# A change to a kernel

A Trainium2 kernel in Tile for eight cores. Each change is traced through the code before it is run; then its result is given, and at the end why.

## The inputs

From the reference program:

~~~python
D_MODEL = 1024
BATCH = 1
SEQ = 1024
DEPTH = 1
MEM_LEN = 256
POOL_WIDTH = 512
POOL_GROUPS = 4
POOL_GROUP_DIM = POOL_WIDTH // POOL_GROUPS
POOL_WINDOWS = (2, 4, 8, 16)
MEM_HEADS = 4
MEM_HEAD_DIM = 128
MEM_WIDTH = MEM_HEADS * MEM_HEAD_DIM
RWKV_HEAD_DIM = 64
RWKV_WIDTH = D_MODEL
RWKV_HEADS = RWKV_WIDTH // RWKV_HEAD_DIM
DECAY_LORA = 64
ICLR_LORA = 64
VRES_LORA = 32
GATE_LORA = 128
RWKV_COLS = 3 * RWKV_WIDTH + DECAY_LORA + ICLR_LORA + GATE_LORA
N_BRANCH = 3
OFF_Q = POOL_WIDTH
OFF_RWKV = OFF_Q + MEM_WIDTH
OFF_GATE = OFF_RWKV + RWKV_COLS
IN_COLS = OFF_GATE + N_BRANCH * D_MODEL
D_FF = 2816
CONV_WIDTH = 3
NORM_EPS = 1e-6
LNX_EPS = 64e-5
L2_EPS = 1e-12
kernel_name = "hybrid_pool_rwkv7_memxattn_convffn"
~~~

The reference program's inputs, by name, type and shape, before any split over the cores:

~~~text
x: bfloat16 [1, 1024, 1024]
mem: bfloat16 [1, 256, 1024]
mem_norm: bfloat16 [1024]
norm_mix_pre: bfloat16 [1, 1024]
norm_mix_post: bfloat16 [1, 1024]
w_in: bfloat16 [1, 1024, 7424]
mu_shift: bfloat16 [1, 3328]
pool_w: bfloat16 [1, 4, 128, 128]
pool_b: bfloat16 [1, 512]
pool_scale: bfloat16 [1, 512]
w_proj_pool: bfloat16 [1, 512, 1024]
w_mem_kv: bfloat16 [1, 1024, 1024]
w_proj_mem: bfloat16 [1, 512, 1024]
w0: bfloat16 [1, 1024]
w_up_decay: bfloat16 [1, 64, 1024]
a0: bfloat16 [1, 1024]
w_up_a: bfloat16 [1, 64, 1024]
w_up_g: bfloat16 [1, 128, 1024]
k_k: bfloat16 [1, 1024]
k_a: bfloat16 [1, 1024]
r_k: bfloat16 [1, 16, 64]
ln_x_w: bfloat16 [1, 1024]
ln_x_b: bfloat16 [1, 1024]
v0: bfloat16 [0, 1024]
w_down_v: bfloat16 [0, 1024, 32]
w_up_v: bfloat16 [0, 32, 1024]
w_proj_rwkv: bfloat16 [1, 1024, 1024]
gate_b: bfloat16 [1, 3, 1024]
w_o: bfloat16 [1, 1024, 1024]
norm_ffn_pre: bfloat16 [1, 1024]
norm_ffn_post: bfloat16 [1, 1024]
w_ffn_up: bfloat16 [1, 1024, 5632]
conv_w: bfloat16 [1, 3, 5632]
conv_b: bfloat16 [1, 5632]
w_ffn_down: bfloat16 [1, 2816, 1024]
~~~

## The kernel

This version passes the check below. Parts that the changes do not touch are left out, as marked.

~~~python
import concourse.bass as bass
import concourse.tile as tile
from concourse import mybir
from concourse.replica_groups import PhysicalAddress, get_dma_mask_from_physical, logical_to_physical_core_id
from concourse.kernels.custom_comms.mesh import tile_mesh_allgather_device, tile_mesh_alltoall_device
BF = mybir.dt.bfloat16
F32 = mybir.dt.float32
I32 = mybir.dt.int32
U8 = mybir.dt.uint8
AL = mybir.AluOpType
AF = mybir.ActivationFunctionType
AX = mybir.AxisListType
# ... lines 13 to 37 left out
def kernel(tc: tile.TileContext, ins: dict, outs: list) -> None:
    nc = tc.nc
    mm = nc.tensor.matmul
    V = nc.vector
    A = nc.scalar
    G = nc.gpsimd
    cst = tc.alloc_tile_pool(name="cst", bufs=1)
    mnp = tc.alloc_tile_pool(name="mnp", bufs=1)
    psp = tc.alloc_tile_pool(name="psp", bufs=1, space=bass.MemoryType.PSUM)
    OFFS = dict(hA=0, hB=9216, wr=18432, wl=30720, wq=49472, wp=57664, mem=65856, wkv=69952)
    o_ = 34816
    for n_, sz in (("kva", 4096), ("vm", 2048), ("pr", 2048), ("prT", 2048), ("qT", 1024), ("kvo", 512), ("mn", 2048)):
        OFFS[n_] = o_
# ... lines 51 to 53 left out
    for n_, sz in (("mT", 4096), ("hp", 2368), ("zp", 2368), ("ic", 2080), ("s2", 2368), ("s4", 1792), ("pool_t", 1056)):
        OFFS[n_] = o_
        o_ += sz
    assert o_ <= 88384, o_
    OFFS["s8"] = OFFS["mT"]
    OFFS["s16"] = OFFS["mT"] + 1216
    OFFS.update(wpr=49472, wo=33088, wpp=0, wpm=8192)
# ... lines 61 to 65 left out
    for n_, sz in (("AR", 4096), ("Arb", 2048), ("Ark", 2048), ("MT", 2048), ("RP", 2048),
                   ("vtok", 2048), ("btok", 2048), ("ktok", 2048), ("SS", 2176), ("Bt", 2048), ("ke", 2048), ("Kt", 2048), ("GT", 2048),
                   ("X0", 2048), ("XT0", 2048), ("TPa", 2048), ("TPb", 2048), ("Aak", 2048), ("wdec", 256), ("wgu", 256), ("WC", 64)):
        OFFS[n_] = nb
        nb += sz
    RE = nb
    OFFS.update({"zr0": SL[0], "zr1": SL[1], "zr2": SL[2], "zr3": SL[3], "zr4": SL[4], "lor": SL[5], "sgd": SL[6],
# ... lines 73 to 75 left out
                 "t1_0": FS[0], "t1_1": SL[7], "t1_2": OFFS["vtok"], "t1_3": OFFS["Arb"], "t1_4": FS[2]})
    o_ = (RE + 63) // 64 * 64
    TG = o_
    for n_, sz in (("tgs", 6272), ("tgr", 6272), ("m0", 2112)):
        OFFS[n_] = o_
        o_ += sz
    OFFS["lz"] = OFFS["tgr"] + 2304
    OFFS["yo"] = SL[0]
    UPO = [16384, 24576, 65856, 74048, OFFS["Bt"], OFFS["X0"]] + [RB + 8192 * i for i in range(5)]
    WDO = [RB + 40960 + 4096 * i for i in range(5)] + [49472 + 4096 * i for i in range(4)] + [16384, 20480]
    assert WDO[4] + 4096 <= OFFS["Bt"], (WDO[4], OFFS["Bt"])
    o_ = 0
    for n_, sz in (("mg", 2112), ("sqo", 2112), ("og", 2112), ("x1", 2112), ("x1g", 2112), ("h2", 2112)):
        OFFS[n_] = o_
        o_ += sz
    assert o_ <= 65856
    OFFS["ofl"] = OFFS["mg"]
    OFFS["ob"] = OFFS["og"]
    o_ = TG
    for n_, sz in (("act", 5632), ("c0", 3072), ("c1", 3072), ("d0", 1024)):
        OFFS[n_] = o_
        o_ += sz
    OFFS["d1"] = o_
    o_ += 1024
    def T(name, shape, dt, off=None, **kw):
        return mnp.tile(list(shape), dt, name=name, offset=OFFS[name] if off is None else off, **kw)
    nb_ = {"d": 0, "s": 0, "g": 0}
    def big(name, dt=F32):
        nb_["d"] ^= 1
        return psp.tile([128, 1024], dt, name=name, offset=4096 * nb_["d"])
    def one(name):
        nb_["s"] ^= 1
        return psp.tile([128, 512], F32, name=name, offset=2048 * (4 + nb_["s"]))
    def side(name, shape=(128, 512), dt=F32, tag=None):
        if tag is None:
            nb_["g"] ^= 1
            tag = "tg"[nb_["g"]]
        return psp.tile(list(shape), dt, name=name, offset=2048 * (6 if tag == "g" else 7))
# ... lines 114 to 145 left out
    def wdma(out, in_, after=None):
# ... lines 147 to 157 left out
    onesb = cst.tile([128, 128], BF, name="onesb")
    G.memset(onesb[:], 1.0)
    zer = cst.tile([128, 512], BF, name="zer")
    G.memset(zer[:], 0.0)
    G.affine_select(out=ident[:], in_=onesb[:], pattern=[[-1, 128]], compare_op=AL.is_equal, fill=0.0, base=0, channel_multiplier=1)
# ... lines 163 to 175 left out
    epst = cst.tile([128, 1], F32, name="epst")
    G.memset(epst[:], 1e-6)
    m_eq = cst.tile([128, 64], BF, name="m_eq")
    V.tensor_tensor(m_eq[:], coli[:], rowi[:], AL.is_equal)
    def bc8(m):
        return m[:].unsqueeze(1).to_broadcast([128, 8, 64])
    def bc16(m):
        return m[:].unsqueeze(1).to_broadcast([128, 16, 64])
# ... lines 184 to 191 left out
    halfneg = cst.tile([128, 1], F32, name="halfneg")
    G.memset(halfneg[:], -0.5)
    def rstd1(ssum, name, n, eps):
        t = cst.tile([128, 1], F32, name=name)
        G.tensor_scalar(t[:], ssum, 1.0 / n, eps, AL.mult, AL.add)
        G.tensor_tensor(t[:], t[:], halfneg[:], AL.pow)
# ... lines 198 to 200 left out
    def rows(i):
        return slice(64 * i, 64 * i + 64)
    def keepwarm(n, name):
        d_ = one(name)
        for _ in range(n):
            mm(d_[:], zer[:, 0:128], zer[:], start=True, stop=True)
    junk = cst.tile([128, 1024], BF, name="junk")
    ss = cst.tile([128, 16], F32, name="ss")
    rsx = cst.tile([128, 16], F32, name="rsx")
    prm = cst.tile([128, 88], F32, name="prm")
    prg = cst.tile([128, 8], F32, name="prg")
    warm = cst.tile([128, 4], F32, name="warm")
    def table(func):
        A.activation(warm[:, 0:1], onesb[:, 0:1], func)
    table(AF.Abs_reciprocal_sqrt)
    A.activation(junk[:], xo[:], AF.Square, accum_out=ss[:, 8:9])
    A.activation(rsx[:, 8:9], ss[:, 8:9], AF.Abs_reciprocal_sqrt, scale=1.0 / 1024, bias=epst[:])
    keepwarm(7, "wu0")
    pG = side("pG", (128, 1024), BF)
# ... lines 220 to 230 left out
    pcol = cst.tile([128, 2], F32, name="pcol")
# ... lines 232 to 239 left out
    dgx = T("dg8", [128, 128], BF, OFFS["tgr"])
# ... lines 241 to 244 left out
    with tc.collective(replica_groups=ALL, shared_outs=h8 + [lz[:]], sems=5) as cc:
        incs = []
        for kh in range(2):
            px = one(f"px8{kh}")
# ... lines 249 to 251 left out
            for j in range(2):
                ks = slice(4 * kh + 2 * j, 4 * kh + 2 * j + 2)
                V.tensor_tensor(hown[:, ks, :], px[:, 256 * j:256 * j + 256].rearrange("p (k c) -> p k c", k=2),
                                prg[:, ks].unsqueeze(2).to_broadcast([128, 2, 128]), AL.mult)
                incs.append(cc.remote_dma_broadcast_einops(h8[2 * kh + j], hown[:, ks, :].rearrange("p k c -> p (k c)"),
# ... lines 257 to 260 left out
        V.scalar_tensor_tensor(cblk[:], bones[:], -1.0 / 64, ident[:], AL.mult, AL.add)
# ... lines 262 to 287 left out
        plz = side("plz")
# ... lines 289 to 297 left out
    TP += [idfill(f"TP{k}", OFFS["TPa" if k % 2 else "TPb"]) for k in range(1, 3)]
# ... lines 299 to 331 left out
    pA = side("pA", (128, 1024), BF)
    nc.tensor.transpose(pA[:, 0:9], prA[:], ident[0:9, 0:9])
    V.tensor_copy(prm[:, 0:9], pA[:, 0:9])
    prd = cst.tile([128, 48], F32, name="prd")
    V.tensor_scalar(prd[:, 0:5], prm[:, 0:5], -1.0, 1.0, AL.mult, AL.add)
    V.tensor_scalar(prd[:, 5:7], prm[:, 5:7], 0.5, None, AL.mult)
    V.tensor_scalar(prd[:, 7:8], prm[:, 7:8], -1.0, None, AL.mult)
    V.tensor_scalar(prd[:, 8:9], prm[:, 8:9], 0.5, None, AL.mult)
    V.tensor_scalar(prd[:, 9:10], prm[:, 8:9], -0.5, 1.0, AL.mult, AL.add)
    mT = T("mT", [128, 8, 256], BF)
    dmt = [T(f"dm{t}", [128, 128], BF, OFFS["mn"] + 256 * t) for t in range(2)]
# ... lines 343 to 345 left out
    V.tensor_copy(pcol[:, 0:1], ptab[:, bass.ds(pid_v, 1)])
    V.tensor_scalar(pcol[:, 1:2], pcol[:, 0:1], 1.0, None, AL.min)
    for g in range(4):
        V.tensor_scalar(ic[:, g, 0:17], tio[:, 0:17], pcol[:, 0:1], float(2 << g), AL.add, AL.min)
    V.tensor_scalar(ic[:, :, 0:17], ic[:, :, 0:17], 1.0, None, AL.max)
    V.reciprocal(ic[:, :, 0:17], ic[:, :, 0:17])
    table(AF.Tanh)
    HS = [slice(0, 512), slice(512, 1024)]
# ... lines 354 to 376 left out
    for n_, t_ in (("h0", 16.7), ("h1", 18.2), ("h2", 19.7), ("h3", 21.2), ("lz", 23.0), ("d_r", 16.0), ("d_v", 24.9), ("d_g0", 26.8), ("d_par", 27.8),
# ... lines 378 to 384 left out
    xT = cst.tile([128, 8, 130], BF, name="xT")
# ... lines 386 to 389 left out
    op("A", "xTc", .95, ["pxo"], lambda: A.activation(xT[:, :, 2:130], PS["pxo"][:].rearrange("p (k c) -> p k c", k=8), AF.Copy), use=["pxo"])
# ... lines 391 to 405 left out
    for t in (2, 3, 4):
        for i in H2:
            def f(t=t, i=i):
                A.activation(L(T1[t][0], *f1k)[:, HS[i]], PS[f"z{t}{i}"][:], AF.Copy, scale=prd[:, PM[t]:PM[t] + 1])
            op("A", f"t1_{t}{i}", .54, [f"z{t}{i}_6"] + T1[t][1], f, use=[f"z{t}{i}"])
            def f(t=t, i=i):
                z, t1 = L(ZN[t], *bf1k), TL[T1[t][0]]
                mu_ = prm[:, PM[t]:PM[t] + 1]
                o = 512 * i
                V.scalar_tensor_tensor(z[:, o + 1:o + 512], PS[f"z{t}{i}"][:, 0:511], mu_, t1[:, o + 1:o + 512], AL.mult, AL.add)
                if i == 0:
                    V.tensor_copy(z[:, 0:1], t1[:, 0:1])
                else:
                    V.scalar_tensor_tensor(z[:, 512:513], PS[f"z{t}0"][:, 511:512], mu_, t1[:, 512:513], AL.mult, AL.add)
            op("V", f"mix{t}{i}", .70, [f"t1_{t}{i}"] + ([f"z{t}0_6"] if i else []), f, use=[f"z{t}{i}", f"z{t}0"])
    def lmix_ops(t, nm, t1n, zn, deps):
        for i in H2:
            def f(i=i):
                t1 = L(t1n, *f1k)
                A.activation(t1[:, HS[i]].rearrange("p (r c) -> p r c", r=4), lz[:, 4 * i:4 * i + 4, t * 128:t * 128 + 128], AF.Copy, scale=prd[:, t:t + 1])
            op("A", f"{nm}t{i}", .55, ["lz"] + deps, f)
            def f(i=i):
# ... lines 428 to 432 left out
                r0, r1 = 4 * i, 4 * i + 4
                V.scalar_tensor_tensor(z3[:, r0:r1, 1:128], src[:, r0:r1, 0:127], prm[:, t:t + 1], t3[:, r0:r1, 1:128], AL.mult, AL.add)
                s0 = max(r0, 1)
                V.scalar_tensor_tensor(z3[:, s0:r1, 0:1], src[:, s0 - 1:r1 - 1, 127:128], prm[:, t:t + 1], t3[:, s0:r1, 0:1], AL.mult, AL.add)
# ... lines 437 to 440 left out
    for i in H2:
        sl = HS[i]
        def f(sl=sl):
            A.activation(L("lor", *bf1k)[0:64, sl], TL["zr0"][0:64, sl], AF.Tanh)
        op("A", f"lor{i}", .52, [f"lm{i}"], f)
        op("G", f"lorg{i}", .5, [f"lor{i}"], lambda sl=sl: G.tensor_copy(TL["lor"][64:128, sl], TL["zr0"][64:128, sl]))
        op("P", f"pw{i}", .22, [f"lor{i}"], lambda i=i, sl=sl: mm(PS[f"pw{i}"][:], wdec[0:64, :], TL["lor"][0:64, sl], start=True, stop=True), al=F5(f"pw{i}"))
        op("A", f"tw{i}", .57, [f"pw{i}"], lambda i=i, sl=sl: A.activation(L("tw", *f1k)[:, sl], PS[f"pw{i}"][:], AF.Tanh, scale=0.5, bias=prd[:, 5:6]), use=[f"pw{i}"])
        op("G", f"sg{i}", .6, [f"tw{i}"], lambda i=i, sl=sl: G.tensor_scalar(sg65[:, 8 * i:8 * i + 8, 1:65], b8(TL["tw"][:, sl]), 0.5, 0.5, AL.mult, AL.add))
        def f(i=i):
            cum = L("cum", [128, 16, 65], F32)
            fl = lambda t_: t_[:, 8 * i:8 * i + 8].rearrange("p c t -> p (c t)")
            V.tensor_tensor_scan(fl(cum), fl(msk65), fl(sg65), 0.0, AL.mult, AL.add)
        op("V", f"scan{i}", 1.13, [f"sg{i}"], f)
        op("P", f"pa{i}", .22, [f"lorg{i}"], lambda i=i, sl=sl: mm(PS[f"pa{i}"][:], wdec[64:128, :], TL["lor"][64:128, sl], start=True, stop=True), al=F5(f"pa{i}"))
        op("A", f"ta{i}", .57, [f"pa{i}", "lm0", "lm1"], lambda i=i, sl=sl: A.activation(L("ta", *f1k)[:, sl], PS[f"pa{i}"][:], AF.Tanh, scale=0.5, bias=prd[:, 6:7]), use=[f"pa{i}"])
        op("G", f"na{i}", .52, [f"ta{i}"], lambda sl=sl: G.tensor_scalar(L("na", *bf1k)[:, sl], TL["ta"][:, sl], -0.5, -0.5, AL.mult, AL.add))
        op("A", f"sq{i}", .55, [f"mix2{i}"], lambda sl=sl: A.activation(L("sq", *bf1k)[:, sl], TL["zr2"][:, sl], AF.Square, scale=prd[:, 7:8]))
# ... lines 459 to 462 left out
    nkt = [cst.tile([128, 16], F32, name=f"nk{c_}") for c_ in "xyt"]
    def f():
        x, y, t = nkt
        V.tensor_scalar(x[:], PS["pkk"][:, 0:16], 1e-12, None, AL.add)
        V.tensor_scalar(y[:].bitcast(I32), x[:].bitcast(I32), -0.5, float(0x5F3759DF), AL.mult, AL.add)
        for _ in range(2):
            V.tensor_tensor(t[:], y[:], y[:], AL.mult)
            V.scalar_tensor_tensor(t[:], t[:], -0.5, x[:], AL.mult, AL.mult)
            V.scalar_tensor_tensor(y[:], t[:], 1.5, y[:], AL.add, AL.mult)
        V.tensor_copy(L("nkb", [128, 16, 64], BF, OFFS["ke"])[:], y[:].unsqueeze(2).to_broadcast([128, 16, 64]))
# ... lines 473 to 477 left out
    for i in H2:
        sl, cs = HS[i], slice(8 * i, 8 * i + 8)
        op("P", f"pbk{i}", .25, ["nk"], lambda i=i: head_bcast(PS[f"pbk{i}"], TL["nkb"], 4 * i, 4), al=F5(f"pbk{i}"))
        op("A", f"W65{i}", .53, [f"scan{i}"], lambda cs=cs: A.activation(L("W65", [128, 16, 65], BF)[:, cs], TL["cum"][:, cs], AF.Exp, scale=-CDEC))
        op("A", f"Wi{i}", .53, [f"scan{i}"], lambda cs=cs: A.activation(L("Wi", [128, 16, 64], BF)[:, cs], TL["cum"][:, cs, 1:65], AF.Exp, scale=CDEC))
        op("G", f"AR1{i}", 1.04, [f"mix3{i}", f"W65{i}"], lambda sl=sl, cs=cs: G.tensor_tensor(L("AR", [128, 2, 16, 64], BF)[:, 1, cs], b8(TL["zr3"][:, sl]), TL["W65"][:, cs, 1:65], AL.mult))
        op("V", f"kk{i}", .66, [f"mix2{i}", f"pbk{i}"], lambda i=i, sl=sl: V.scalar_tensor_tensor(L("kk", *bf1k)[:, sl], TL["zr2"][:, sl], prd[:, 7:8], PS[f"pbk{i}"][:], AL.mult, AL.mult), use=[f"pbk{i}"])
        op("V", f"b1{i}", .34, [f"kk{i}", f"na{i}"], lambda sl=sl: V.tensor_tensor(L("b1", *bf1k)[:, sl], TL["kk"][:, sl], TL["na"][:, sl], AL.mult))
        op("V", f"AR0{i}", .34, [f"kk{i}", f"W65{i}"], lambda sl=sl, cs=cs: V.tensor_tensor(L("AR", [128, 2, 16, 64], BF)[:, 0, cs], b8(TL["kk"][:, sl]), TL["W65"][:, cs, 0:64], AL.mult))
        op("V", f"Bt{i}", .34, [f"b1{i}", f"Wi{i}"], lambda sl=sl, cs=cs: V.tensor_tensor(L("Bt", [128, 16, 64], BF)[:, cs], b8(TL["b1"][:, sl]), TL["Wi"][:, cs], AL.mult))
        op("V", f"fk{i}", .42, [f"ta{i}", "pkk"], lambda sl=sl: V.tensor_scalar(L("fk", *bf1k)[:, sl], TL["ta"][:, sl], prd[:, 8:9], prd[:, 9:10], AL.mult, AL.add))
        op("V", f"ke{i}", .34, [f"mix2{i}", f"fk{i}", "pbk0", "pbk1"], lambda sl=sl: V.tensor_tensor(L("ke", *bf1k)[:, sl], TL["zr2"][:, sl], TL["fk"][:, sl], AL.mult))
        op("V", f"Kt{i}", .34, [f"ke{i}", f"Wi{i}"], lambda sl=sl, cs=cs: V.tensor_tensor(L("Kt", [128, 16, 64], BF)[:, cs], b8(TL["ke"][:, sl]), TL["Wi"][:, cs], AL.mult))
        op("G", f"rkr{i}", 1.06, ["ke0", "ke1", f"mix3{i}"], lambda sl=sl: G.tensor_tensor(L("rkr", *bf1k)[:, sl], TL["zr3"][:, sl], TL["ke"][:, sl], AL.mult))
    def f():
        WC = TL["WC"] = T("WC", [128, 16], F32)
        A.activation(WC[:], TL["cum"][:, :, 64], AF.Exp, scale=-CDEC)
    op("A", "WC", .11, ["scan0", "scan1"], f)
    cvw = cst.tile([128, 136], F32, name="cvw")
# ... lines 497 to 502 left out
    def f():
        pcv = PS["pcv"]
        V.tensor_copy(prm[:, 9:88], pcv[:, 136:215])
        V.tensor_scalar(prd[:, 24:27], pcv[:, 132:135], 0.5, None, AL.mult)
    op("V", "lp0", .25, ["pcv"], f, use=["pcv"])
    def f():
        V.tensor_copy(cvw[:, 0:132], PS["pcv"][:, 0:132])
        V.tensor_tensor(prd[:, 12:16], prm[:, 12:16], prm[:, 16:20], AL.mult)
        V.tensor_scalar(prd[:, 16:24], prm[:, 28:36], 0.5, None, AL.mult)
        V.tensor_scalar(bonr[:], bones[:], prm[:, 9:10], None, AL.mult)
# ... lines 513 to 517 left out
    for b_ in range(3):
        for i in H2:
            key = f"gt{b_}{i}"
            for s in range(4):
                op("P", f"{key}_{s}", 2 * PEm, ["h0", "h1", "h2", "h3", f"d_g{b_}"] + ([f"{key}_{s - 1}"] if s else []), zcol(0, 3 + b_, i, 2 * s, 2, key),
                   al=F5(key) if s == 0 else None, use=[key])
            op("A", f"tgs{b_}{i}", .57, [f"{key}_3", "lp0"], lambda b_=b_, i=i, key=key: A.activation(
                tgs[:, 4 * i:4 * i + 4, b_, 2:130], PS[key][:].rearrange("p (r c) -> p r c", r=4), AF.Tanh, scale=0.5, bias=prd[:, 24 + b_:25 + b_]), use=[key])
# ... lines 526 to 549 left out
        op("G", f"ArbG{h}", 1.11, [f"Arb{h}"], lambda h=h: G.tensor_tensor(TL["Arb"][:, h], TL["Arb"][:, h], bc8(mb_upe), AL.mult))
# ... lines 551 to 557 left out
        op("V", f"Aak{h}", .6, [f"gK{h}0"], lambda h=h: V.tensor_tensor(L("Aak", hq, BF)[:, h], q8(PS[f"gK{h}0"][:]), bc8(mb_up), AL.mult), use=[f"gK{h}0"])
        op("A", f"Ark{h}", .48, [f"gK{h}1", "mix30", "mix31"], lambda h=h: A.activation(L("Ark", hq, BF)[:, h], q8(PS[f"gK{h}1"][:]), AF.Copy), use=[f"gK{h}1"])
        op("G", f"ArkG{h}", 1.11, [f"Ark{h}"], lambda h=h: G.tensor_tensor(TL["Ark"][:, h], TL["Ark"][:, h], bc8(mb_upe), AL.mult))
# ... lines 561 to 566 left out
    for k in range(1, 6):
        mk = hu(mlev[k][:], k, 0).unsqueeze(1).to_broadcast([128, 8, 32 >> k, 1 << k])
        if k >= 3:
            def f(k=k):
                TP.append(idfill(f"TP{k}", OFFS["TPa" if k % 2 else "TPb"]))
# ... lines 572 to 603 left out
    op("V", "btok", .6, ["ptb", "mix20", "mix21"], lambda: V.tensor_copy(L("btok", *tks)[:], tv("ptb")), use=["ptb"])
    op("P", "ptk", .5, ["Kt0", "Kt1"], lambda: tok_mm("ptk", TL["Kt"]), al=B1("ptk"))
    op("V", "ktok", .6, ["ptk"], lambda: V.tensor_copy(L("ktok", *tks)[:], tv("ptk")), use=["ptk"])
# ... lines 607 to 622 left out
    for u in H2:
        qs = slice(4 * u, 4 * u + 4)
# ... lines 625 to 630 left out
            op("V", f"PQa{h}{u}", .34, [key, "sg0", "sg1"], lambda h=h, qs=qs, key=key: V.tensor_copy(L("PQ", *PQs)[:, h, qs, 0, :], q4(PS[key][:])[:, :, 0, :]), use=[key])
            op("A", f"PQz{h}{u}", .30, [key, "sg0", "sg1"], lambda h=h, qs=qs, key=key: A.activation(L("PQ", *PQs)[:, h, qs, 1, :], q4(PS[key][:])[:, :, 1, :], AF.Copy), use=[key])
        pqa, pqz = [f"PQa{h}{u}" for h in H2], [f"PQz{h}{u}" for h in H2]
        for p in H2:
# ... lines 635 to 638 left out
            def f(p=p, o4=o4, qr=qr, up=up):
                mm(PS["pM" + up][:, 0:256], ident[:], m_eq[:].unsqueeze(1).to_broadcast([128, 4, 64]), start=True, stop=False)
# ... lines 641 to 652 left out
            def f(p=p, qs=qs, up=up, e4=e4):
                WCv = TL["WC"][:].rearrange("p (q a) -> p a q", a=2)
                V.tensor_tensor(L("NW", hq, F32)[:, p, qs, :], e4("pN" + up), WCv[:, p, qs].unsqueeze(2).to_broadcast([128, 4, 64]), AL.mult)
# ... lines 656 to 671 left out
    op("V", "S0", .1, ["NW00"], lambda: V.tensor_copy(L("SS", [128, 17, 64], BF)[:, 1, :], TL["NW"][:, 0, 0, :]))
    for c in range(1, 16):
        q, p = divmod(c, 2)
        u = c // 8
        if c < 15:
# ... lines 677 to 680 left out
            op("V", f"S{c}", .2, [f"pS{c}", f"NW{u}{p}"], lambda c=c, q=q, p=p: V.scalar_tensor_tensor(
                TL["SS"][:, c + 1, :], PS[f"pS{c}"][:, 0:64], TL["WC"][:, c:c + 1], TL["NW"][:, p, q, :], AL.mult, AL.add), use=[f"pS{c}"], bonus=4)
        def f(c=c, q=q, p=p, u=u):
            if c == 1:
                mm(PS["ya0"][:, 0:64], zer[:, 0:128], zer[:, 0:64], start=True, stop=True)
# ... lines 686 to 691 left out
    for i in H2:
        sl = HS[i]
        op("A", f"sgd{i}", .52, [f"lg{i}"], lambda sl=sl: A.activation(L("sgd", *bf1k)[:, sl], TL["zr1"][:, sl], AF.Tanh, scale=0.5))
        op("G", f"sgdG{i}", .52, [f"sgd{i}"], lambda sl=sl: G.tensor_scalar(TL["sgd"][:, sl], TL["sgd"][:, sl], 0.5, 0.5, AL.mult, AL.add))
        op("P", f"pgu{i}", .22, [f"sgdG{i}", "d_mem"], lambda i=i, sl=sl: mm(PS[f"pgu{i}"][:], wgu[:], TL["sgd"][:, sl], start=True, stop=True), al=F5(f"pgu{i}"))
        op("A", f"gg{i}", .48, [f"pgu{i}", "b10", "b11"], lambda i=i, sl=sl: A.activation(L("gg", *bf1k)[:, sl], PS[f"pgu{i}"][:], AF.Copy), use=[f"pgu{i}"])
        op("A", f"ggw{i}", .57, [f"pgu{i}", "lp0", "pw0", "pw1", "pa0", "pa1"], lambda i=i, sl=sl: A.activation(L("ggw", *bf1k)[:, sl], PS[f"pgu{i}"][:], AF.Copy, scale=prm[:, 10:11]), use=[f"pgu{i}"])
        op("P", f"pb{i}", .22, [f"rkr{i}", "lp1"], lambda i=i, sl=sl: mm(PS[f"pb{i}"][:], bonr[:], TL["rkr"][:, sl], start=True, stop=True), al=F5(f"pb{i}"))
        op("V", f"bon{i}", .6, [f"pb{i}", f"mix4{i}", "ke0", "ke1", "kk0", "kk1", "sq0", "sq1"], lambda i=i, sl=sl: V.tensor_tensor(L("bon", *bf1k)[:, sl], PS[f"pb{i}"][:], TL["zr4"][:, sl], AL.mult), use=[f"pb{i}"])
        for j in H2:
            s4_ = slice(512 * i + 256 * j, 512 * i + 256 * j + 256)
            op("V", f"bo2{i}{j}", .4, [f"bon{i}", f"gg{i}", "lp0"], lambda s4_=s4_: V.scalar_tensor_tensor(
                TL["bon"][:, s4_], TL["bon"][:, s4_], prm[:, 11:12], TL["gg"][:, s4_], AL.add, AL.mult))
# ... lines 705 to 713 left out
    op("A", "table", 1.3, tabs, lambda: table(AF.Abs_reciprocal_sqrt))
    for i in H2:
        sl = HS[i]
        def f(i=i, sl=sl):
            V.tensor_tensor(L("y", *bf1k)[:, sl], PS[f"ya{i}"][:], TL["Yb"][:, 4 * i:4 * i + 4].rearrange("p q a t -> p (q a t)"), AL.add)
        op("V", f"y{i}", .6, ["ya_7" if i == 0 else "ya_15", f"Yb{i}0", f"Yb{i}1", "AR00", "AR01", "b10", "b11"], f, use=[f"ya{i}"])
        op("A", f"ysq{i}", .52, [f"y{i}", "AR10", "AR11", "rkr0", "rkr1"], lambda sl=sl: A.activation(L("ysq", *bf1k)[:, sl], TL["y"][:, sl], AF.Square))
# ... lines 721 to 724 left out
        def f(i=i):
            ny = TL[f"ny{i}b"] = T(f"ny{i}b", [128, 8, 64], BF)
            A.activation(ny[:], PS[f"pvv{i}"][:, 0:8].unsqueeze(2).to_broadcast([128, 8, 64]), AF.Abs_reciprocal_sqrt, bias=eln[:])
        op("A", f"ny{i}", .57, [f"pvv{i}", "table", "Bt0", "Bt1", "Kt0", "Kt1"], f, use=[f"pvv{i}"])
        op("V", f"yg{i}", .34, [f"y{i}", f"ggw{i}"] + pqall, lambda sl=sl: V.tensor_tensor(L("yg", *bf1k)[:, sl], TL["y"][:, sl], TL["ggw"][:, sl], AL.mult))
        op("P", f"pby{i}", .25, [f"ny{i}"], lambda i=i: head_bcast(PS[f"pby{i}"], TL[f"ny{i}b"], 0, 4), al=F5(f"pby{i}"))
        op("V", f"y1{i}", .6, [f"yg{i}", f"pby{i}"], lambda i=i, sl=sl: V.tensor_tensor(L("y1", *bf1k)[:, sl], TL["yg"][:, sl], PS[f"pby{i}"][:], AL.mult), use=[f"pby{i}"])
        op("V", f"yo{i}", .34, [f"y1{i}", f"bo2{i}0", f"bo2{i}1", "lor0", "lor1", "lorg0", "lorg1"], lambda i=i, sl=sl: V.tensor_tensor(
            yo_()[:, 4 * i:4 * i + 4, 2:130], TL["y1"][:, sl].rearrange("p (r c) -> p r c", r=4), TL["bon"][:, sl].rearrange("p (r c) -> p r c", r=4), AL.add))
# ... lines 734 to 747 left out
    for t in H2:
        op("A", f"msq{t}", 1.05, ["d_mem"], lambda t=t: A.activation(junk[:], mem[:, t, :], AF.Square, accum_out=ss[:, 9 + t:10 + t]))
    def f():
        G.tensor_scalar(rm[:], ss[:, 9:11], 1.0 / 1024, 1e-6, AL.mult, AL.add)
        G.tensor_tensor(rm[:], rm[:], halfneg[:].to_broadcast([128, 2]), AL.pow)
    op("G", "rm", .9, ["msq0", "msq1"], f)
    op("V", "dmt", .33, ["rm"], lambda: [V.tensor_scalar(dmt[t][:], ident[:], rm[:, t:t + 1], None, AL.mult) for t in H2])
    op("G", "wkvm", 1.9, ["d_wkv", "lp0"], lambda: G.tensor_tensor(wkv[:], wkv[:], prm[:, 20:28].unsqueeze(2).to_broadcast([128, 8, 128]), AL.mult))
# ... lines 756 to 797 left out
    for g2 in H2:
        key = f"pss{g2}"
# ... lines 800 to 807 left out
        def f(g2=g2, key=key):
            for i in H2:
                hh = 2 * g2 + i
                A.activation(pr[:, hh, :], PS[key][:, i * 256:(i + 1) * 256], AF.Exp, scale=sc, bias=mx[:, hh:hh + 1], accum_out=sme[:, hh:hh + 1])
# ... lines 812 to 830 left out
    def f():
        G.tensor_copy(hx[:, 0:8].rearrange("p (a b) -> p a b", b=2), oT[:, :, 128:130])
        G.tensor_copy(hx[:, 8:24].rearrange("p (a b) -> p a b", b=2), xT[:, :, 128:130])
        tile_mesh_allgather_device(tc, hxr[:, 1:9, :], hx[:], "R p c -> S p R c", replica_groups=ALL)
    op("C", "hxr", .6, ["oT", "xTc"], f, lag=3.0)
    def f():
        V.tensor_copy(oT[:, :, 0:2], hxr[:, bass.ds(pid_v, 1), 0:8].rearrange("p o (a b) -> p (o a) b", b=2))
        V.tensor_copy(xT[:, :, 0:2], hxr[:, bass.ds(pid_v, 1), 8:24].rearrange("p o (a b) -> p (o a) b", b=2))
# ... lines 839 to 847 left out
    op("V", "hp", .4, ["h0", "h1", "h2", "h3"], f)
    for g2 in H2:
        key = f"pzp{g2}"
# ... lines 851 to 858 left out
    op("G", "s2", 1.36, ["zp0", "zp1"], lambda: G.tensor_tensor(s2[:, :, 1:146], zp[:, :, 1:146], zp[:, :, 0:145], AL.add))
    op("G", "s4", 1.04, ["s2"], lambda: G.tensor_tensor(s4[:, :, 3:146], s2[:, 1:4, 3:146], s2[:, 1:4, 1:144], AL.add))
    def f():
        s8 = L("s8", [128, 2, 146], F32)
        G.tensor_tensor(s8[:, :, 7:146], s4[:, 1:3, 7:146], s4[:, 1:3, 3:142], AL.add)
    op("G", "s8", .72, ["s4", "pkv"], f)
    def f():
        s8, s16 = TL["s8"], L("s16", [128, 1, 146], F32)
        G.tensor_tensor(s16[:, :, 15:146], s8[:, 1:2, 15:146], s8[:, 1:2, 7:138], AL.add)
# ... lines 868 to 870 left out
        op("G", f"ic{g}", .42, [n_], lambda g=g, n_=n_: G.tensor_tensor(ic[:, g, :], {"s2": s2, "s4": s4}.get(n_, TL.get(n_))[:, 0, 16:146], ic[:, g, :], AL.mult))
    op("G", "pool", 1.23, [f"ic{g}" for g in range(4)], lambda: G.tensor_tensor(pool_t[:], ic[:], zp[:, :, 16:146], AL.subtract))
    for g2 in H2:
        key = f"pmx{g2}"
# ... lines 875 to 878 left out
        def f(g2=g2, key=key):
            for i in H2:
                g = 2 * g2 + i
                A.activation(mix[:, g, :], PS[key][:, i * 130:(i + 1) * 130], AF.Identity, scale=prm[:, 16 + g:17 + g], bias=prd[:, 12 + g:13 + g])
        op("A", f"mix_{g2}", .7, [key, "lp1"], f, use=[key])
    mtp = cst.tile([128, 2, 3, 130], BF, name="mtp")
    CB = [(0, 3), (3, 3), (6, 2)]
    for n_, (c0, cn) in enumerate(CB):
        for br in H2:
            key = f"pyb{c0}{br}"
            for i in range(cn):
                def f(c0=c0, br=br, i=i, key=key):
                    wt, rh = ((W["wpp"], mix), (W["wpm"], oT))[br]
                    for g in range(4):
                        mm(PS[key][:, i * 130:(i + 1) * 130], wt[:, g, (c0 + i) * 128:(c0 + i + 1) * 128], rh[:, g, :], start=(g == 0), stop=(g == 3))
                op("P", f"{key}_{i}", .28, (["mix_0", "mix_1", "wpp"], ["halo", "wpm"])[br] + ([f"{key}_{i - 1}"] if i else []), f,
                   al=F5(key) if i == 0 else None, use=[key])
            def f(c0=c0, cn=cn, br=br, key=key):
                V.scalar_tensor_tensor(mtp[:, br, 0:cn, :], W["tgr"][:, c0:c0 + cn, 2 * br, :], 1.0, PS[key][:, 0:cn * 130].rearrange("p (a b) -> p a b", a=cn), AL.add, AL.mult)
            op("V", f"mtp{c0}{br}", .47, [f"{key}_{cn - 1}", "tgr"] + ([f"m0{CB[n_ - 1][0]}"] if n_ else []), f, use=[key])
        def f(c0=c0, cn=cn):
            m0 = W["m0"] = L("m0", [128, 8, 130], BF)
            V.tensor_tensor(m0[:, c0:c0 + cn, :], mtp[:, 0, 0:cn, :], mtp[:, 1, 0:cn, :], AL.add)
        op("V", f"m0{c0}", .28, [f"mtp{c0}0", f"mtp{c0}1"], f)
    gfpost = cst.tile([128, 1024], BF, name="gfpost")
    upw = [None] * 11
# ... lines 905 to 912 left out
    def load_up(j, after=None):
        t = T(f"up{j}", [128, 8, 2, 256], BF, UPO[j])
        for gv in range(2):
            wdma(out=t[:, :, gv, :], in_=wup[:, gv * DFF + j * 256:gv * DFF + (j + 1) * 256].rearrange("(k p) c -> p k c", p=128), after=after)
        upw[j] = t
    def load_dn(j, after=None):
# ... lines 919 to 926 left out
    op("S", "gfpost", 0.8, zall, lambda: wdma(out=gfpost[:], in_=ins["norm_ffn_post"][0:1, :].to_broadcast([128, 1024])), bonus=50)
# ... lines 928 to 931 left out
    op("S", "up0", 3.2, hused, lambda: load_up(0), lag=2, bonus=-1)
# ... lines 933 to 954 left out
    bankfree = [17.1] * 8
# ... lines 956 to 958 left out
    PRI = {"h0": 23.41, "h1": -17.9, "h2": -7.95, "h3": -34.78, "lz": 85.02, "d_r": 0.68, "d_v": -3.99, "d_g0": -50.88, "d_par": 31.12, "d_mem": -58.94, "d_g1": -55.88,
# ... lines 960 to 994 left out
           "bo210": -84.38, "bo211": -66.96, "table": -41.53, "y0": -15.33, "ysq0": 122.78, "pvv0": 1.48, "ny0": 9.59, "yg0": 9.97, "pby0": 50.33, "y10": -13.53,
# ... lines 996 to 1003 left out
           "pyb00_2": -97.6, "mtp00": -24.15, "pyb01_0": -16.3, "pyb01_1": -0.06, "pyb01_2": -123.94, "mtp01": 6.88, "m00": -39.22, "pyb30_0": 2.52, "pyb30_1": -94.67,
           "pyb30_2": -72.99, "mtp30": 22.4, "pyb31_0": -47.63, "pyb31_1": -99.76, "pyb31_2": -89.19, "mtp31": -34.24, "m03": -58.85, "pyb60_0": -29.83,
           "pyb60_1": -71.42, "mtp60": -43.31, "pyb61_0": -46.47, "pyb61_1": -49.84, "mtp61": -7.91, "m06": -38.46, "gfpost": 161.34, "up1": -79.73, "wpr": -23.26,
           "wpp": 8.01, "wpm": -60.66, "up0": -164.7, "up2": -153.81, "up3": -130.17, "wo": -20}
    for n in ORDER:
        OPS[n].pr = path[n] + PRI.get(n, 0.0)
    ndep = {n: len(OPS[n].deps) for n in ORDER}
    ready = [n for n in ORDER if ndep[n] == 0]
    LAT = 0.2
    plan = []
    kw = [0]
    def start(n):
        o = OPS[n]
        t = o.at
        for d in o.deps:
            t = max(t, done[d] + (0.0 if OPS[d].e == o.e else LAT))
        if o.e == "X":
            return t
        t = max(t, free[o.e])
        if o.e == "C":
            t = max(t, free["G"])
        if o.al:
            if not any(b is not None for b in bankfree):
                return None
            t = max(t, min(b for b in bankfree if b is not None))
        return t
    while ready:
        st = {n: start(n) for n in ready}
        cand = [n for n in ready if st[n] is not None]
        n0 = min(cand, key=lambda n: (st[n], -OPS[n].pr))
        e, t0 = OPS[n0].e, st[n0]
        win = {"P": .12, "V": .15, "A": .15, "G": .2}.get(e, 0.0)
        n = max((m for m in cand if OPS[m].e == e and st[m] <= t0 + win), key=lambda m: OPS[m].pr)
        o, t = OPS[n], st[n]
        if e == "P" and t - free["P"] > 0.6:
            bs = [b for b in range(8) if bankfree[b] is not None and bankfree[b] <= free["P"]]
            cnt = int((t - free["P"] - .3) * .75 / .213)
            if bs and cnt > 0:
                kw[0] += 1
                plan.append(("kw", bs[-1], cnt, kw[0]))
        if o.al:
            b = min((b for b in range(8) if bankfree[b] is not None), key=lambda b: (bankfree[b] > t, -bankfree[b] if bankfree[b] <= t else bankfree[b]))
            where[o.al[0]] = b
            bankfree[b] = None
            plan.append(("alloc", o.al, b))
        plan.append(("op", n, t))
        end = t + o.dur
        done[n] = end + o.lag
        if e != "X":
            free[e] = end
        if e == "C":
            free["G"] = end
            free["C"] = end + o.lag
        for k in set(o.use):
            nuse[k] -= 1
            lastuse[k] = max(lastuse.get(k, 0.0), end)
            if nuse[k] == 0:
                bankfree[where[k]] = lastuse[k] + (.15 if e != "P" else 0.0)
        ready.remove(n)
        for s in succ[n]:
            ndep[s] -= 1
            if ndep[s] == 0:
                ready.append(s)
    assert len(done) == len(ORDER), [n for n in ORDER if n not in done]
    for it in plan:
        if it[0] == "kw":
            d_ = psp.tile([128, 512], F32, name=f"kw{it[3]}", offset=2048 * it[1])
            for _ in range(it[2]):
                mm(d_[:], zer[:, 0:128], zer[:], start=True, stop=True)
        elif it[0] == "alloc":
            key, shape, dt = it[1]
            PS[key] = psp.tile(list(shape), dt, name=key, offset=2048 * it[2])
        else:
            fn = OPS[it[1]].fn
            if fn:
                fn()
    yoc = TL["yoc"]
    free_run[0] = True
    for j in range(11):
        load_dn(j, yoc)
# ... lines 1084 to 1104 stand in the diff
                mm(po_ap(ct), wo[:, k, ct * 128:(ct + 1) * 128], mg[:, k, :], start=False, stop=(k == 7 and ct in (2, 5, 7)))
    def chan_rsqrt(srcs, n, name):
        ps = one(name)
        for i, s_ in enumerate(srcs):
            mm(ps[:, 0:130], onesb[:], s_, start=(i == 0), stop=(i == len(srcs) - 1))
        rb = cst.tile([128, 130], BF, name=name + "b")
        A.activation(rb[:], ps[:, 0:130], AF.Abs_reciprocal_sqrt, scale=1.0 / n, bias=epst[:])
        return rb
    sqo = T("sqo", [128, 8, 130], BF)
    og = T("og", [128, 8, 130], BF)
    for c0, cn in CB:
        v3 = po_ap(c0, cn).rearrange("p (a b) -> p a b", a=cn)
        A.activation(sqo[:, c0:c0 + cn, :], v3, AF.Square)
        V.tensor_tensor(og[:, c0:c0 + cn, :], v3, prd[:, 16 + c0:16 + c0 + cn].unsqueeze(2).to_broadcast([128, cn, 130]), AL.mult)
    r1 = chan_rsqrt([sqo[:, i, :] for i in range(8)], 4096, "n1")
# ... lines 1120 to 1139 stand in the diff
    oblk = tc.collective(replica_groups=ALL, shared_outs=[oall[:, 0], oall[:, 1]], sems=2)
    occ = oblk.__enter__()
    pF = [psp.tile([128, 512], F32, name=f"pF{i}", offset=2048 * i) for i in range(2)]
    def down(j):
        for half in range(2):
            sl = slice(half * 512, half * 512 + 512)
# ... lines 1146 to 1153 stand in the diff
        for gv in range(2):
            pu = side(f"pu{j}{gv}", tag="gt"[j % 2]) if gv == 0 else one(f"pu{j}{gv}")
            for i in range(2):
                for k in range(8):
                    mm(pu[:, i * 130:(i + 1) * 130], upw[j][:, k, gv, i * 128:(i + 1) * 128], h2[:, k, :], start=(k == 0), stop=(k == 7))
            c = T(f"c{j}{gv}", [128, 2, 128], F32, OFFS[f"c{gv}"] + 1024 * (j % 3))
            c2 = T(f"d{j}{gv}", [128, 2, 128], BF, OFFS[f"d{gv}"] + 512 * (j % 2))
            for i in range(2):
                ct = gv * 22 + 2 * j + i
                A.activation(c[:, i, :], pu[:, i * 130 + 2:i * 130 + 130], AF.Identity, scale=cvw[:, 88 + ct:89 + ct], bias=prm[:, 44 + ct:45 + ct])
                V.scalar_tensor_tensor(c[:, i, :], pu[:, i * 130 + 1:i * 130 + 129], cvw[:, 44 + ct:45 + ct], c[:, i, :], AL.mult, AL.add)
                V.scalar_tensor_tensor(c2[:, i, :], pu[:, i * 130:i * 130 + 128], cvw[:, ct:ct + 1], c[:, i, :], AL.mult, AL.add)
            cv.append(c2)
        A.activation(cv[0][:], cv[0][:], AF.Gelu_apprx_tanh)
        V.tensor_tensor(act[:, 2 * j:2 * j + 2, :], cv[0][:], cv[1][:], AL.mult)
        if 1 <= j <= 8:
            down(j - 1)
    px1 = psp.tile([128, 1024], BF, name="px1", offset=4096)
    for k in range(8):
        nc.tensor.transpose(px1[:, k * 128:(k + 1) * 128], x1[:, k, 2:130], ident[:])
    xrow = T("xrow", [128, 1024], BF, OFFS["x1g"])
# ... lines 1175 to 1213 stand in the diff
    V.tensor_tensor(o1[:], o1[:], gfpost[:, HS[1]], AL.mult)
    V.tensor_tensor(ob[:, HS[1]], o1[:], xrow[:, HS[1]], AL.add)
    msched.__exit__(None, None, None)
    for arm in tc.SwitchCoreId([ET.Pool]):
        rank = arm.logical % 8
        phys = [logical_to_physical_core_id(arm.logical - rank + r, arm.node_id_4, trn_type="TRN2") for r in range(8)]
        dst = PhysicalAddress.from_phys(phys[0])
        masks = [get_dma_mask_from_physical(p_, phys[0]) for p_ in phys]
        assert phys[rank] == arm.pa.phys
        for i in range(2):
            occ.remote_dma(oall[:, i, rank, :], ob[:, HS[i]], remote_sem=occ.sems[i], dma_engine_mask=masks[rank],
                           routing_id=dst.rid, pid=dst.pnc)
        if rank == 0:
            for i in range(2):
                occ.wait_inc(occ.sems[i], sum(m_.bit_count() for m_ in masks), acquire=[oall[:, i]])
    for i in range(2):
        nc.sync.dma_start(out=outs[0][0, :, HS[i]].rearrange("(r p) c -> p r c", p=128), in_=oall[:, i])
    oblk.__exit__(None, None, None)
    for p_ in (psp, mnp, cst):
        p_.release()
~~~

## The check

Each version is built for the chip and then run in the instruction-level simulator with its race detector on. The run must end, and the outputs must be finite and agree with the reference within bounds. A version can fail by a data race, a semaphore race, a deadlock, NaN or inf, wrong values, a read of memory that it has not written, or a refusal by the build. The simulator fills memory that was never written with NaN and refuses most reads of bytes that still belong to an earlier tile. Tile gives a tile its slot at its first write; tiles of one tag take their slots in the order in which the code first writes them, while other ready work may be reordered; a deadlock over slots is found when the kernel is built. The race detector takes semaphore waits and drains, with what follows from them, as order. Queue order serves between TensorE's matmuls and transposes, except in the row-tile case below; on another engine it does not order a compute instruction's write after an earlier compute instruction's read, whatever the distance. It also counts as data races, when nothing orders them, two engines on one PSUM bank and 32-partition quadrant, reads included; two matmuls from different row tiles of one tiling mode into one bank and quadrant; and two Pool instructions in which different Q7 cores both read or both write the same 16 partitions, the cores being counted from each operand's start partition. A wait on an engine's compute instruction covers its earlier compute instructions. Most reads of SBUF or PSUM bytes last written under another tensor's name are refused, padding included.

## Change 1, to the kernel above

~~~diff
--- before.py
+++ after.py
@@ -1084,21 +1084,23 @@
         if j + 3 >= 4 and j + 3 <= 10:
             load_up(j + 3, yoc)
     m0, wpr, wo = W["m0"], W["wpr"], W["wo"]
-    pO = [psp.tile([128, 512], F32, name=f"pO{i}", offset=2048 * i) for i in range(3)]
+    fb = sorted(range(8), key=lambda b: bankfree[b])
+    pO = [psp.tile([128, 512], F32, name=f"pO{i}", offset=2048 * fb[i]) for i in range(3)]
     def po_ap(c0, n=1):
         b = c0 // 3
         return pO[b][:, (c0 - 3 * b) * 130:(c0 - 3 * b + n) * 130]
-    keepwarm(3, "wu1")
+    prmb = cst.tile([128, 8], BF, name="prmb")
+    V.tensor_copy(prmb[:], prm[:, 36:44])
+    for c0, cn in CB:
+        mm(po_ap(c0, cn), zer[:, 0:128], zer[:, 0:cn * 130], start=True, stop=False)
     mg = T("mg", [128, 8, 130], BF)
     for c0, cn in CB:
-        p_ = one(f"pyr{c0}")
+        p_ = psp.tile([128, 512], F32, name=f"pyr{c0}", offset=2048 * fb[3 + c0 // 3])
         for i in range(cn):
             for k in range(8):
                 mm(p_[:, i * 130:(i + 1) * 130], wpr[:, k, (c0 + i) * 128:(c0 + i + 1) * 128], yrecv[:, k, :], start=(k == 0), stop=(k == 7))
         V.scalar_tensor_tensor(mg[:, c0:c0 + cn, :], W["tgr"][:, c0:c0 + cn, 1, :], 1.0, p_[:, 0:cn * 130].rearrange("p (a b) -> p a b", a=cn), AL.add, AL.mult)
         V.tensor_tensor(mg[:, c0:c0 + cn, :], mg[:, c0:c0 + cn, :], m0[:, c0:c0 + cn, :], AL.add)
-    for c0, cn in CB:
-        mm(po_ap(c0, cn), zer[:, 0:128], zer[:, 0:cn * 130], start=True, stop=False)
     for c0, cn in CB:
         for ct in range(8):
             for k in range(c0, c0 + cn):
@@ -1120,20 +1122,49 @@
     keepwarm(4, "wu2")
     x1 = T("x1", [128, 8, 130], BF)
     x1g = T("x1g", [128, 8, 130], BF)
-    KS = (slice(0, 5), slice(5, 8))
-    for sl in KS:
-        V.tensor_tensor(og[:, sl], og[:, sl], r1[:].unsqueeze(1).to_broadcast([128, sl.stop - sl.start, 130]), AL.mult)
-    for sl in KS:
-        V.tensor_tensor(x1[:, sl], og[:, sl], xT[:, sl], AL.add)
-        A.activation(sqo[:, sl], x1[:, sl], AF.Square)
-    V.tensor_tensor(x1g[:], x1[:], prm[:, 36:44].unsqueeze(2).to_broadcast([128, 8, 130]), AL.mult)
-    V.tensor_scalar(x1g[:, :, 0:2], x1g[:, :, 0:2], pcol[:, 1:2], None, AL.mult)
-    r2 = chan_rsqrt([sqo[:, i, :] for i in range(8)], 1024, "n2")
-    keepwarm(6, "wu3")
+    KA, KB = slice(0, 6), slice(6, 8)
+    def rb_(r, n):
+        return r[:].unsqueeze(1).to_broadcast([128, n, 130])
+    V.tensor_tensor(og[:, KA], og[:, KA], rb_(r1, 6), AL.mult)
+    G.tensor_tensor(og[:, KB], og[:, KB], rb_(r1, 2), AL.mult)
+    V.tensor_tensor(x1[:, KA], og[:, KA], xT[:, KA], AL.add)
+    G.tensor_tensor(x1[:, KB], og[:, KB], xT[:, KB], AL.add)
+    A.activation(sqo[:, KA], x1[:, KA], AF.Square)
+    A.activation(sqo[:, KB], x1[:, KB], AF.Square)
+    V.tensor_tensor(x1g[:, KA], x1[:, KA], prmb[:, KA].unsqueeze(2).to_broadcast([128, 6, 130]), AL.mult)
+    V.tensor_tensor(x1g[:, KB], x1[:, KB], prmb[:, KB].unsqueeze(2).to_broadcast([128, 2, 130]), AL.mult)
+    p0 = [side("pu00", tag="g"), one("pu01")]
+    n2 = psp.tile([128, 512], F32, name="n2", offset=2048 * 7)
+    act = T("act", [128, 22, 128], BF)
+    def up0(i, ks):
+        for gv in range(2):
+            for k in ks:
+                mm(p0[gv][:, i * 130:(i + 1) * 130], upw[0][:, k, gv, i * 128:(i + 1) * 128], x1g[:, k, :], start=(k == 0), stop=(k == 7))
+    up0(0, range(6))
+    for k in range(8):
+        mm(n2[:, 0:130], onesb[:], sqo[:, k, :], start=(k == 0), stop=(k == 7))
+    up0(0, range(6, 8))
+    up0(1, range(8))
+    r2 = cst.tile([128, 130], BF, name="n2b")
+    A.activation(r2[:], n2[:, 0:130], AF.Abs_reciprocal_sqrt, scale=1.0 / 1024, bias=epst[:])
+    table(AF.Gelu_apprx_tanh)
+    V.tensor_scalar(r2[:, 0:2], r2[:, 0:2], pcol[:, 1:2], None, AL.mult)
     h2 = T("h2", [128, 8, 130], BF)
     for sl in (slice(0, 3), slice(3, 8)):
-        V.tensor_tensor(h2[:, sl], x1g[:, sl], r2[:].unsqueeze(1).to_broadcast([128, sl.stop - sl.start, 130]), AL.mult)
-    table(AF.Gelu_apprx_tanh)
+        V.tensor_tensor(h2[:, sl], x1g[:, sl], rb_(r2, sl.stop - sl.start), AL.mult)
+    s0 = [T(f"s0{gv}", [128, 2, 130], F32, OFFS[("sqo", "mg")[gv]]) for gv in range(2)]
+    c_ = [T(f"c0{gv}", [128, 2, 128], F32, OFFS[f"c{gv}"]) for gv in range(2)]
+    d_ = [T(f"d0{gv}", [128, 2, 128], BF, OFFS[f"d{gv}"]) for gv in range(2)]
+    for gv in range(2):
+        V.tensor_tensor(s0[gv][:], p0[gv][:, 0:260].rearrange("p (i t) -> p i t", i=2), rb_(r2, 2), AL.mult)
+    for gv in range(2):
+        for i in range(2):
+            ct = gv * 22 + i
+            A.activation(c_[gv][:, i, :], s0[gv][:, i, 2:130], AF.Identity, scale=cvw[:, 88 + ct:89 + ct], bias=prm[:, 44 + ct:45 + ct])
+            V.scalar_tensor_tensor(c_[gv][:, i, :], s0[gv][:, i, 1:129], cvw[:, 44 + ct:45 + ct], c_[gv][:, i, :], AL.mult, AL.add)
+            V.scalar_tensor_tensor(d_[gv][:, i, :], s0[gv][:, i, 0:128], cvw[:, ct:ct + 1], c_[gv][:, i, :], AL.mult, AL.add)
+    A.activation(d_[0][:], d_[0][:], AF.Gelu_apprx_tanh)
+    V.tensor_tensor(act[:, 0:2, :], d_[0][:], d_[1][:], AL.mult)
     msched.__exit__(None, None, None)
     oall = T("oall", [128, 2, 8, 512], BF, 33088)
     G.memset(oall[:], 0.0)
@@ -1146,8 +1177,7 @@
             for i in range(2):
                 kk_ = 2 * j + i
                 mm(pF[half][:], act[:, kk_, :], wdw[kk_][:, sl], start=(kk_ == 0), stop=(kk_ == 21))
-    act = T("act", [128, 22, 128], BF)
-    for j in range(11):
+    for j in range(1, 11):
         cv = []
         if j == 10:
             break
@@ -1175,39 +1205,37 @@
     A.activation(xrow[:], px1[:], AF.Copy)
     msched = tc.manual_schedule(engines={ET.PE, ET.DVE, ET.Activation})
     msched.__enter__()
-    pus = [side("pu100", tag="g"), one("pu101")]
+    pus = [[psp.tile([128, 512], F32, name=f"pu10{gv}0", offset=2048 * (2 + gv)) for gv in range(2)], [side("pu1001", tag="g"), one("pu1011")]]
     cs_ = [T(f"c10{gv}", [128, 2, 128], F32, OFFS[f"c{gv}"] + 1024) for gv in range(2)]
     ds_ = [T(f"d10{gv}", [128, 2, 128], BF, OFFS[f"d{gv}"]) for gv in range(2)]
     for i in range(2):
         for gv in range(2):
             for k in range(8):
-                mm(pus[gv][:, i * 130:(i + 1) * 130], upw[10][:, k, gv, i * 128:(i + 1) * 128], h2[:, k, :], start=(k == 0), stop=(k == 7))
+                mm(pus[i][gv][:, 0:130], upw[10][:, k, gv, i * 128:(i + 1) * 128], h2[:, k, :], start=(k == 0), stop=(k == 7))
     down(8)
     for i in range(2):
         for gv in range(2):
             ct = gv * 22 + 20 + i
-            A.activation(cs_[gv][:, i, :], pus[gv][:, i * 130 + 2:i * 130 + 130], AF.Identity, scale=cvw[:, 88 + ct:89 + ct], bias=prm[:, 44 + ct:45 + ct])
+            A.activation(cs_[gv][:, i, :], pus[i][gv][:, 2:130], AF.Identity, scale=cvw[:, 88 + ct:89 + ct], bias=prm[:, 44 + ct:45 + ct])
         for gv in range(2):
-            pu, c, c2 = pus[gv], cs_[gv], ds_[gv]
+            pu, c, c2 = pus[i][gv], cs_[gv], ds_[gv]
             ct = gv * 22 + 20 + i
-            V.scalar_tensor_tensor(c[:, i, :], pu[:, i * 130 + 1:i * 130 + 129], cvw[:, 44 + ct:45 + ct], c[:, i, :], AL.mult, AL.add)
-            V.scalar_tensor_tensor(c2[:, i, :], pu[:, i * 130:i * 130 + 128], cvw[:, ct:ct + 1], c[:, i, :], AL.mult, AL.add)
+            V.scalar_tensor_tensor(c[:, i, :], pu[:, 1:129], cvw[:, 44 + ct:45 + ct], c[:, i, :], AL.mult, AL.add)
+            V.scalar_tensor_tensor(c2[:, i, :], pu[:, 0:128], cvw[:, ct:ct + 1], c[:, i, :], AL.mult, AL.add)
         A.activation(ds_[0][:, i], ds_[0][:, i], AF.Gelu_apprx_tanh)
         V.tensor_tensor(act[:, 20 + i, :], ds_[0][:, i], ds_[1][:, i], AL.mult)
     down(9)
     for i in range(2):
         for half in range(2):
             mm(pF[half][:], act[:, 20 + i, :], wdw[20 + i][:, HS[half]], start=False, stop=(i == 1))
-    cv = ds_
-    A.activation(warm[:, 1:2], cv[0][:, 0, 0:1], AF.Abs_reciprocal_sqrt)
     pgf = T("ofl", [128, 512], F32)
     ob = T("ob", [128, 1024], BF)
     for i in range(2):
-        A.activation(junk[:, HS[i]], pF[i][:], AF.Square, accum_out=ss[:, 11 + i:12 + i])
-    V.tensor_scalar(ss[:, 13:14], ss[:, 11:12], 1.0 / 1024, 1e-6, AL.mult, AL.add)
+        A.activation(junk[:, HS[i]], pF[i][:], AF.Square, scale=1.0 / 32, accum_out=ss[:, 11 + i:12 + i])
+    V.tensor_scalar(ss[:, 13:14], ss[:, 11:12], 1e-6, None, AL.add)
     V.tensor_tensor(pgf[:, HS[0]], pF[0][:], gfpost[:, HS[0]], AL.mult)
     rs3 = cst.tile([128, 1], F32, name="rs3")
-    A.activation(rs3[:], ss[:, 12:13], AF.Abs_reciprocal_sqrt, scale=1.0 / 1024, bias=ss[:, 13:14])
+    G.tensor_scalar(rs3[:], ss[:, 12:13], ss[:, 13:14], -0.5, AL.add, AL.pow)
     V.scalar_tensor_tensor(ob[:, HS[0]], pgf[:, HS[0]], rs3[:], xrow[:, HS[0]], AL.mult, AL.add)
     o1 = T("o1", [128, 512], BF, OFFS["ofl"] + 2048)
     A.activation(o1[:], pF[1][:], AF.Copy, scale=rs3[:])
~~~

### Trace

1. Hunks in order.
 - Hunk 1: `fb` sorts the eight `bankfree` values. `pO` moves from banks 0-2 to `fb[0..2]` and `pyr` from `one` to `fb[3..5]`. `wu1` goes, `prmb` (bf16 copy of `prm[:, 36:44]`) comes, and the three zeroing matmuls move ahead of `pyr`.
 - Hunk 2: `og` and `x1` are split between V (chunks 0-5) and G (6-7). The `x1g` mask moves onto `r2`. The first up-projection runs on `x1g`, into `p0` (bank 6 and a `one` bank), with `n2` in bank 7. `s0`, `c_`, `d_` are new, and `act` is created earlier.
 - Hunk 3: the loop starts at 1.
 - Hunk 4: `pus` becomes four banks. The final norm moves its 1/1024 into Square, and `rs3` moves to Pool. The `warm` activation and `cv` go.

2. `fb = sorted(range(8), key=lambda b: bankfree[b])`. Could an entry still be `None`, so that the comparison fails? The plan sets `bankfree[b] = None` at an allocation and gives a time at `if nuse[k] == 0`. The assertion `len(done) == len(ORDER)` means every op has run, so every listed use has been counted down. The `nuse` setup is among the left-out lines; the printed part leaves eight numbers for any key that has a use. The printed consumers carry `use=`, for example `kk` for `pbk`, `y` for `ya`, `mtp` for `pyb`.

3. Do `pO` and `pyr` meet in a bank? `c0 // 3` for 0, 3, 6 gives 0, 1, 2, so `pyr` takes `fb[3]`, `fb[4]`, `fb[5]`, all different from `fb[0..2]`. This matters because `pO` is now open while the `pyr` groups issue `start=True`. The Trainium skill's PSUM page says such a start clears the written-bits of its whole bank on the quadrants written. The banks differ, so `pO` keeps its bits. Each `po_ap(c0, cn)` zero covers 390, 390 and 260 columns, all that the later `start=False` matmuls write; all are TensorE instructions in order.

4. `pO` may now lie in bank 4 or 5, where `one` allocates. The next `one` is `n1`, which comes in the code after the Square and the `og` multiply have read all of `pO`. `keepwarm(4, "wu2")` follows `n1`. Different tiles on the same bytes are separated by Tile's release, and every waiter stands after what it waits for, so there is neither an overwrite nor a cycle.

5. Parity of `one`: hunk 1 removes four toggles (`wu1`, three `pyr`), an even number. Before, the order was n1=a, wu2=b, n2=a, wu3=b, pu01=a. Now it is n1=a, wu2=b, pu01=a. The loop j=1 gives b, j=9 gives b, and `pu1011` gives a. `p0` is in bank 6 and a (4 or 5), `n2` in 7, all distinct. j=1 takes "t", bank 7, after the `r2` activation has read `n2`.

6. The open groups in `p0`. `up0(0, range(6))` issues gv=0 k=0..5, then gv=1 k=0..5, in two banks. `n2` runs k=0..7 in a third. `up0(0, range(6, 8))` finishes both groups with k=7 as stop. Only then does `up0(1, range(8))` issue a `start=True` in the same banks, at columns 130-259. It clears bits of finished columns 0-129, not data, so the sums stand.

7. The split `og`/`x1`. V writes `og[:, 0:6]`, G writes `og[:, 6:8]`; both read `r1` in SBUF. G touches no PSUM. G then reads its own `og[:, KB]` and `xT` into `x1[:, KB]`. All operands start at partition 0, so each Q7 core reads its own partitions; Tile tracks the dependency. `sqo[:, KA]` and `sqo[:, KB]` together give eight chunks, 6+2, and `x1g` the same, so `n2` reads nothing unwritten. `og` as a whole was written by the three CB trips.

8. `prmb` is written by V from `prm[:, 36:44]`, which `lp0` writes inside 9..87. Its growth is 16 bytes per partition before padding. Any rounding to bf16 is at most of the size of the rounding that `x1g` already has.

9. Is the mask still equivalent? Before: `x1g[:, :, 0:2]` times `pcol[:, 1:2]`, after which `r2` came from `sqo`, which was taken from unmasked `x1`. Now `r2[:, 0:2]` is multiplied before `h2` and before `s0`. Per token, `W @ (x1g * r2) = (W @ x1g) * r2`, so `s0` and `h2` have the same zeroed halo columns. The `s0` multiply is emitted after the mask. It has one PSUM input and one SBUF input, which is legal for VectorE.

10. The j=0 convolution. `s0[gv]` is [128, 2, 130], written in full. Taps read 2:130, 1:129 and 0:128, with weights at 88+ct, 44+ct and ct, where ct is 0, 1, 22, 23. The loop body has the same with j=0. Gelu on `d_[0]` and the product fill `act[:, 0:2]`. The loop from 1 to 9 fills 2..19 and the tail 20, 21. `down(j - 1)` for j=1..8 covers 0..7, then `down(8)`, `down(9)`; the `kk_ == 0` start is still met in `down(0)`.

11. Bytes. `s00` at `sqo` takes 2·130·4 = 1040 of 2112. Its first write follows the `n2` matmuls, the last readers of `sqo`. `s01` at `mg` follows the wo matmuls. Later `ofl` (2048 at `mg`) and `o1` (1024 from 2048) overlay both, after the taps have read them. `act` at TG takes 22·128·2 = 5632; `c0` starts there, at TG+5632. `d1` ends at TG+13824, over `tgr` and `m0`, which were last read in `mg`. The names `s00`, `c00`, `d00` do not occur twice in printed lines: the loop now begins at `c10`, and the tail uses `c100`.

12. Tail banks. `pu1000` and `pu1010` are at banks 2, 3; `px1` is 1024 bf16 = 2048 bytes at 4096, bank 2 only. Its reader, the `xrow` copy, stands before the first write of `pu1000`. `pF` holds banks 0 and 1. `pu1001` is bank 6, last held by j=8; `pu1011` is bank a, also j=8. Each tile holds one group at 0:130, and the taps use 2:130, 1:129, 0:128. `pus[i][gv]` matches in writer and readers.

13. Final norm. Square with scale 1/32 gives sums divided by 1024. `ss13 = ss11 + 1e-6`, and `rs3 = (ss12 + ss13)^-0.5`, the same value as before. `ss12` is written by the second Square's accumulator, and Pool waits for it through Tile, as does V's and A's use of `rs3` afterwards. Operands are fp32 SBUF. Is the form legal on Pool? G already runs `tensor_scalar` and an `AL.pow` with -0.5 in the `rm` op, there through `tensor_tensor` and a tile. A pointer and an immediate together occur on V for `ic`. The Trainium skill does not say whether Pool's `tensor_scalar` takes `pow` with an immediate; this remains the one open operand question.

14. The removed `warm[:, 1:2]` write has no printed reader, and `cv` after the loop was read only by that line. The removed keepwarms carried no result. Semaphores of `oblk` are untouched.

15. No order, value or space fault follows from the printed lines. The riskiest new access is the early-opened `pO` beside `pyr`, closed by `offset=2048 * fb[3 + c0 // 3]`. The residual risks are Pool's `pow` form and a bank left `None`. The forecast is a pass.

Verdict before the run: it passes the check (chance of passing: 83 in 100).

### Result

The version was refused by the build.

~~~text
AssertionError: tensor_scalar on nc.gpsimd: op0=add and op1=pow must each be one of bypass, add, subtract, mult, max, min, is_equal, is_gt, is_ge, is_le, is_lt, the Pool engine's TENSOR_SCALAR op set (neuron-cc: NCC_IXCG966 "Instruction engine check failed (Pool)"; a bit-vector op pair is a Vector-engine-only form there, NCC_IBIR766). not_equal and the bit-vector ops run on nc.vector.tensor_scalar; divide, pow, mod and abs_max on neither engine's tensor_scalar
~~~

## Trying a fix

The build refuses a `tensor_scalar` on `nc.gpsimd` with op0=add and op1=pow. Change 1 sets this off with `G.tensor_scalar(rs3[:], ss[:, 12:13], ss[:, 13:14], -0.5, AL.add, AL.pow)`, which replaced an activation. Step 13 left this operand form open. The message allows `pow` on neither engine's `tensor_scalar`, so moving the line to V would not serve. The kernel's other printed powers, in `rstd1` and `rm`, are `G.tensor_tensor` with `halfneg`. A repair that keeps `rs3` on Pool, without the activation that the change removed, can supply (ss12 + ss13) to the power -0.5 this way: a `tensor_tensor` add into `rs3`, then a `tensor_tensor` pow with `halfneg`. No other printed `tensor_scalar` uses `pow`.

~~~diff
--- before.py
+++ after.py
@@ -1236,5 +1236,6 @@
     V.tensor_tensor(pgf[:, HS[0]], pF[0][:], gfpost[:, HS[0]], AL.mult)
     rs3 = cst.tile([128, 1], F32, name="rs3")
-    G.tensor_scalar(rs3[:], ss[:, 12:13], ss[:, 13:14], -0.5, AL.add, AL.pow)
+    G.tensor_tensor(rs3[:], ss[:, 12:13], ss[:, 13:14], AL.add)
+    G.tensor_tensor(rs3[:], rs3[:], halfneg[:], AL.pow)
     V.scalar_tensor_tensor(ob[:, HS[0]], pgf[:, HS[0]], rs3[:], xrow[:, HS[0]], AL.mult, AL.add)
     o1 = T("o1", [128, 512], BF, OFFS["ofl"] + 2048)
~~~

Both new lines use forms that the passing kernel already runs on Pool, on fp32 columns of 128 partitions in SBUF. `halfneg` is [128, 1] and holds -0.5, so the value is unchanged, and Tile orders the pow after the add. No tile is added. The remaining risk is a second fault behind the refusal, such as the bank choice through `fb` or the early first up-projection; the traced order and sizes speak against it. Chance of passing: 86 in 100.

The patched version passed the check.

The pass confirms that the refused `tensor_scalar` was the one thing that kept this version from passing; it tests none of the change's hunks alone, and the patched version was not run on a chip. The patch cures the fault and keeps `rs3` on Pool. It gives up the single instruction: the add and the power are now two, the second waiting for the first. Bringing back the `Abs_reciprocal_sqrt` activation would also avoid the refused form, but would undo that line of the change.

## Why change 1 failed

The rule is the build's own: on Pool each of the two ops of a `tensor_scalar` is checked against the op set of that instruction, and an op that `tensor_tensor` accepts need not be in it. Before the change, `rs3` came from an `Abs_reciprocal_sqrt` activation on the Scalar engine, so no Pool op set applied to it. Order, data and space play no part.

On a chip. The build refuses this version, so no program exists and nothing reaches a chip.

The trace in hindsight. Step 13 reached the right line and asked the right question, then left it as "the one open operand question". Step 15 still forecast a pass, counting the form as a residual risk. The forecast took `AL.pow` in `tensor_tensor` and a pointer-plus-immediate `tensor_scalar` on V as near enough, though neither shows the op pair on Pool.

The printed code held a strong hint. `rstd1` and the `rm` op both do the affine part in a `G.tensor_scalar` and the power in a separate `G.tensor_tensor` against `halfneg`, a constant tile kept for that exponent. There `mult` and `add` already fill both ops of the `tensor_scalar`, so a second instruction is needed in any case; but if `tensor_scalar` took `pow` with an immediate, that second instruction would not need the tile.

Steps 2 to 12 are not contradicted by the result. The patched version passed with only this line of the failing version changed, which agrees with their findings, though no run tested them one by one.

To carry over. When a change writes a `tensor_scalar`, check each of its two ops against that instruction's op set on the engine chosen, separately from `tensor_tensor`. By the message, `divide`, `pow`, `mod` and `abs_max` are refused in it on Pool and on the Vector engine alike, while `not_equal` and the bit-vector ops are refused only on Pool. Existing code that spends a constant tile on the exponent of a `pow` is a sign that the immediate form may be refused.
